# A change to a kernel

A Trainium2 kernel in Tile. Each change is traced through the code before it is run; then its result is given, and at the end why.

## The inputs

From the reference program:

~~~python
D_MODEL = 1024
BATCH = 1
SEQ = 2048
DEPTH = 2
DEC_BATCH = 1
DEC_SEQ = 512
PAST_LEN = 128
MIX_WIDTH = D_MODEL
POOL_WIDTH = MIX_WIDTH // 2
ATTN_WIDTH = MIX_WIDTH - POOL_WIDTH
POOL_WINDOWS = (2, 4, 8, 16)
N_POOL_GROUPS = len(POOL_WINDOWS)
POOL_GROUP_DIM = POOL_WIDTH // N_POOL_GROUPS
DIFF_HEAD_DIM = 64
N_HEADS = ATTN_WIDTH // (2 * DIFF_HEAD_DIM)
V_HEAD_DIM = 2 * DIFF_HEAD_DIM
ROPE_THETA = 10000.0
Q_BLOCK = 128
NORM_EPS = 1e-6
SUBLN_EPS = 1e-5
IN_WIDTH = 2 * POOL_WIDTH + 4 * ATTN_WIDTH
SPLIT_POINTS = (POOL_WIDTH, 2 * POOL_WIDTH, 2 * POOL_WIDTH + ATTN_WIDTH,
                2 * POOL_WIDTH + 2 * ATTN_WIDTH, 2 * POOL_WIDTH + 3 * ATTN_WIDTH)
kernel_name = "hybrid_pool_diffattn_encoder"
_drawn_inputs = setup_inputs
def setup_inputs(seed: int = 0) -> dict:
    key = jax.random.key(seed)
    ks = jax.random.split(key, 14)
    f32 = jnp.float32
    return {
        "x_prompt": jax.random.normal(ks[0], (BATCH, SEQ, D_MODEL), f32),
        "x_sample": jax.random.normal(ks[1], (DEC_BATCH, DEC_SEQ, D_MODEL), f32),
        "pre_norm_g": 1.0 + 0.02 * jax.random.normal(ks[2], (DEPTH, D_MODEL), f32),
        "w_in": jax.random.normal(ks[3], (DEPTH, D_MODEL, IN_WIDTH), f32) * D_MODEL ** -0.5,
        "pool_w": jax.random.normal(ks[4], (DEPTH, N_POOL_GROUPS, POOL_GROUP_DIM, POOL_GROUP_DIM), f32) * POOL_GROUP_DIM ** -0.5,
        "pool_scale": 1.0 + 0.02 * jax.random.normal(ks[5], (DEPTH, POOL_WIDTH), f32),
        "lambda_q1": 0.1 * jax.random.normal(ks[6], (DEPTH, DIFF_HEAD_DIM), f32),
        "lambda_k1": 0.1 * jax.random.normal(ks[7], (DEPTH, DIFF_HEAD_DIM), f32),
        "lambda_q2": 0.1 * jax.random.normal(ks[8], (DEPTH, DIFF_HEAD_DIM), f32),
        "lambda_k2": 0.1 * jax.random.normal(ks[9], (DEPTH, DIFF_HEAD_DIM), f32),
        "subln_g": 1.0 + 0.02 * jax.random.normal(ks[10], (DEPTH, V_HEAD_DIM), f32),
        "w_out": jax.random.normal(ks[11], (DEPTH, MIX_WIDTH, D_MODEL), f32) * MIX_WIDTH ** -0.5,
        "post_norm_g": 1.0 + 0.02 * jax.random.normal(ks[12], (DEPTH, D_MODEL), f32),
    }
def setup_inputs(seed=0):
    import zlib
    import numpy as np
    out = dict(_drawn_inputs(seed))
    spreads = {}
    factors = {'pool_scale': 3.444, 'lambda_q2': 2.851, 'subln_g': 3.72, 'post_norm_g': 2.752}
    for name, (base, spread) in spreads.items():
        noise = np.random.default_rng([zlib.crc32(name.encode()), seed]).standard_normal(out[name].shape)
        drawn = base * np.exp(spread * noise) if base else spread * noise
        out[name] = __import__('jax').numpy.asarray(drawn.astype(out[name].dtype))
    for name, factor in factors.items():
        out[name] = (out[name] * factor).astype(out[name].dtype)
    return out
~~~

## The kernel

This version passes the check below.

~~~python
import math
from contextlib import ExitStack
import numpy as np
import concourse.bass as bass
import concourse.tile as tile
from concourse import mybir
from concourse._compat import with_exitstack
from concourse.masks import make_identity
F32 = mybir.dt.float32
F32R = mybir.dt.float32r
BF16 = mybir.dt.bfloat16
AF = mybir.ActivationFunctionType
ALU = mybir.AluOpType
AX = mybir.AxisListType
PSUM = bass.MemoryType.PSUM
DRAM = bass.MemoryType.DRAM
P = 128
D = 1024
KT = D // P
DEPTH = 2
H = 4
DH = 64
GROUPS = 4
WINDOWS = (2, 4, 8, 16)
NORM_EPS = 1e-6
SUBLN_EPS = 1e-5
TB = 512
QB = 256
HALO = 8
COLS = {"u": 0, "zp": 512, "q": 1024, "k": 1536, "v": 2048, "za": 2560}
KINDS = ("k", "v", "q", "za", "zp", "u")
def f32(ap):
    return ap.bitcast(F32)
@with_exitstack
def trunk_kernel(ctx: ExitStack, tc: tile.TileContext, a, outs):
    nc = tc.nc
    streams = [
        dict(n="p", S=2048, x=a["x_prompt"], y=outs[0]),
        dict(n="s", S=512, x=a["x_sample"], y=outs[1]),
    ]
    const = ctx.enter_context(tc.tile_pool(name="const", bufs=1))
    small = ctx.enter_context(tc.tile_pool(name="small", bufs=6))
    dram = ctx.enter_context(tc.tile_pool(name="dram", bufs=1, space=DRAM))
    psum = ctx.enter_context(tc.tile_pool(name="psum", bufs=1, space=PSUM))
    BANKS = {"sc": 5, "tr": 1, "ot": 1, "mm": 1}
    def bank(tag):
        return psum.tile([P, TB], F32, name=tag, bufs=BANKS[tag])
    def sbuf(name, bufs, side="left"):
        return tc.tile_pool(name=name, bufs=bufs, side=side, reuse_waits="tile")
    ident = const.tile([P, P], F32, name="ident")
    make_identity(nc, ident)
    ones = const.tile([P, 2], F32, name="ones")
    nc.vector.memset(ones, 1.0)
    mhalf = const.tile([P, 8], F32, name="mhalf")
    nc.vector.memset(mhalf, -0.5)
    efix = const.tile([P, GROUPS, 2 * HALO], F32, name="efix")
    nc.sync.dma_start(efix, a["efix"])
    for st in streams:
        n, S = st["n"], st["S"]
        st["rstat"] = const.tile([P, S // P, H], F32, name=f"rstat_{n}")
        st["ks"] = [[dram.tile([P, 2, S], F32, name=f"ks_{n}{i}{x}") for x in range(2)] for i in range(2)]
        st["qs"] = [[dram.tile([P, 2, S], F32, name=f"qs_{n}{i}{x}") for x in range(2)] for i in range(2)]
        st["vs"] = [[dram.tile([P, S // P, P], F32, name=f"vs_{n}{h}{i}") for i in range(2)] for h in range(H)]
        st["gs"] = [dram.tile([P, S], F32, name=f"gs_{n}{h}") for h in range(H)]
        st["zs"] = [dram.tile([P, S], F32, name=f"zs_{n}{g}") for g in range(GROUPS)]
        st["us"] = [dram.tile([P, S], F32, name=f"us_{n}{g}") for g in range(GROUPS)]
        st["ms"] = [dram.tile([P, 2, S], F32, name=f"ms_{n}{h}") for h in range(H)]
        st["xs"] = dram.tile([S, D], F32, name=f"xs_{n}")
    pr, sa = streams
    def split(hi, lo, src, hi_eng, lo_eng):
        if hi_eng is nc.scalar:
            nc.scalar.activation(hi, src, AF.Copy)
        elif hi_eng is nc.gpsimd:
            nc.gpsimd.tensor_scalar(hi, src, 1.0, 0.0, op0=ALU.mult, op1=ALU.add)
        else:
            nc.vector.tensor_copy(hi, src)
        lo_eng.tensor_tensor(lo, src, f32(hi), op=ALU.subtract)
    def layer_consts(l):
        lam_init = 0.8 - 0.6 * math.exp(-0.3 * l)
        c = {}
        c["gpre"] = const.tile([P, D], F32, name="gpre")
        nc.sync.dma_start(c["gpre"], a["pre_norm_g"][l : l + 1, :].to_broadcast([P, D]))
        lt = const.tile([P, 4, DH], F32, name="lt")
        for i, k in enumerate(("lambda_q1", "lambda_k1", "lambda_q2", "lambda_k2")):
            nc.sync.dma_start(lt[:, i, :], a[k][l : l + 1, :].to_broadcast([P, DH]))
        prod = const.tile([P, 2, DH], F32, name="prod")
        nc.vector.tensor_tensor(prod, lt[:, 0::2, :], lt[:, 1::2, :], op=ALU.mult)
        dots = const.tile([P, 2], F32, name="dots")
        nc.vector.reduce_sum(dots, prod, axis=AX.X)
        ex = const.tile([P, 2], F32, name="ex")
        nc.scalar.activation(ex, dots, AF.Exp)
        nlam = const.tile([P, 1], F32, name="nlam")
        nc.vector.tensor_tensor(nlam, ex[:, 1:2], ex[:, 0:1], op=ALU.subtract)
        nc.vector.tensor_scalar(nlam, nlam, -lam_init, None, op0=ALU.add)
        c["nlam"] = nlam
        sg = const.tile([P, 1], F32, name="sg")
        nc.sync.dma_start(sg, a["subln_g"][l, :].rearrange("(p o) -> p o", o=1))
        nc.vector.tensor_scalar(sg, sg, 0.5 * (1.0 - lam_init), None, op0=ALU.mult)
        c["sg"] = sg
        psc = const.tile([P, GROUPS], F32, name="psc")
        nc.sync.dma_start(psc, a["pool_scale"][l, :].rearrange("(g p) -> p g", p=P))
        nc.vector.tensor_scalar(psc, psc, 0.5, None, op0=ALU.mult)
        c["psc"] = psc
        pwr = const.tile([P, GROUPS, P], F32, name="pwr")
        nc.sync.dma_start(pwr, a["pool_w"][l].rearrange("g c d -> c g d"))
        c["pwh"] = const.tile([P, GROUPS, P], F32R, name="pwh")
        c["pwl"] = const.tile([P, GROUPS, P], F32R, name="pwl")
        split(c["pwh"], c["pwl"], pwr, nc.gpsimd, nc.gpsimd)
        return c
    def norm_block(l, c, st, tb, p, tag):
        src = st["x"] if l == 0 else st["xs"]
        hi = p["ht"].tile([P, KT, TB], F32R, name="hth")
        lo = p["ht"].tile([P, KT, TB], F32R, name="htl")
        cs = p["ht"].tile([P, 2, TB], F32, name="cs")
        nc.sync.dma_start(cs, a["rope"][:, :, tb * TB : (tb + 1) * TB])
        for t in range(4):
            x = p["x"].tile([P, D], F32, name="xt")
            r0 = tb * TB + t * P
            nc.sync.dma_start(x, src[r0 : r0 + P, :])
            junk = p["x"].tile([P, D], BF16, name="junk", bufs=1)
            ss = small.tile([P, 1], F32, name="ss")
            nc.scalar.activation(junk, x, AF.Square, accum_out=ss)
            nc.vector.tensor_scalar(ss, ss, 1.0 / D, NORM_EPS, op0=ALU.mult, op1=ALU.add)
            rs = small.tile([P, 1], F32, name="rs")
            nc.gpsimd.tensor_tensor(rs, ss, mhalf[:, :1], op=ALU.pow)
            nc.vector.scalar_tensor_tensor(x, x, rs, c["gpre"], op0=ALU.mult, op1=ALU.mult)
            for k0 in (0, 4):
                ps = bank(tag)
                for k in range(4):
                    nc.tensor.transpose(ps[:, k * P : (k + 1) * P], x[:, (k0 + k) * P : (k0 + k + 1) * P], ident)
                dst = (slice(None), slice(k0, k0 + 4), slice(t * P, (t + 1) * P))
                split(hi[dst], lo[dst], ps.rearrange("p (k n) -> p k n", k=4), nc.scalar, nc.vector)
        return hi, lo, cs
    def load_w(l, j, p):
        hs, ls = [], []
        for half in range(2):
            ks = slice(4 * half, 4 * half + 4)
            raw = p["wr"].tile([P, 4, 256], F32, name="wr")
            nc.sync.dma_start(raw, a["w_in"][l, j, :, ks, :])
            wh = p["w"].tile([P, 4, 256], F32R, name="wh")
            wl = p["w"].tile([P, 4, 256], F32R, name="wl")
            split(wh, wl, raw, nc.gpsimd, nc.gpsimd)
            hs.append(wh)
            ls.append(wl)
        return hs, ls
    def project(st, tb, kind, pair, w, ht, p, tag):
        wh, wl = w
        hh, hl, cs = ht
        sl = slice(tb * TB, (tb + 1) * TB)
        if kind == "v":
            for t2 in range(2):
                ps = bank(tag)
                for j in range(2):
                    ts = slice((2 * t2 + j) * P, (2 * t2 + j + 1) * P)
                    for k in range(KT):
                        for i, (h, m) in enumerate(((hh, wh), (hl, wh), (hh, wl))):
                            nc.tensor.matmul(ps[:, j * 256 : (j + 1) * 256], lhsT=h[:, k, ts], rhs=m[k // 4][:, k % 4, :], start=k + i == 0, stop=k == KT - 1 and i == 2)
                hl2 = p["t"].tile([P, 2, TB], F32R, name="hl")
                split(hl2[:, 0], hl2[:, 1], ps, nc.scalar, nc.vector)
                t0 = tb * 4 + 2 * t2
                for hh2 in range(2):
                    for i in range(2):
                        nc.sync.dma_start(
                            st["vs"][2 * pair + hh2][i][:, t0 : t0 + 2, :],
                            f32(hl2[:, i]).rearrange("p (j h n) -> p j h n", j=2, h=2)[:, :, hh2, :],
                        )
            return
        raws = []
        for sub in range(2):
            ps = bank(tag)
            ns = slice(sub * P, (sub + 1) * P)
            for k in range(KT):
                for i, (m, h) in enumerate(((wh, hh), (wh, hl), (wl, hh))):
                    nc.tensor.matmul(ps, lhsT=m[k // 4][:, k % 4, ns], rhs=h[:, k, :], start=k + i == 0, stop=k == KT - 1 and i == 2)
            h = 2 * pair + sub
            if kind == "u":
                o = p["t"].tile([P, TB], F32, name="ra")
                nc.scalar.activation(o, ps, AF.Copy)
                nc.sync.dma_start(st["us"][h][:, sl], o)
            elif kind in ("za", "zp"):
                th = p["t"].tile([P, TB], F32, name="rb")
                nc.scalar.activation(th, ps, AF.Tanh, scale=0.5)
                o = p["t"].tile([P, TB], F32, name="ra")
                nc.vector.scalar_tensor_tensor(o, th, 1.0, ps, op0=ALU.add, op1=ALU.mult)
                nc.sync.dma_start(st["gs" if kind == "za" else "zs"][h][:, sl], o)
            else:
                r = p["t"].tile([P, TB], F32, name="ra" if sub == 0 else "rb")
                nc.scalar.activation(r, ps, AF.Copy, scale=DH**-0.5 if kind == "q" else 1.0)
                raws.append(r)
        if kind in ("q", "k"):
            dst = st["qs" if kind == "q" else "ks"][pair]
            for x, (r1, r2, op) in enumerate(((raws[0], raws[1], ALU.subtract), (raws[1], raws[0], ALU.add))):
                t1 = p["t"].tile([P, TB], F32, name="t1")
                t2 = p["t"].tile([P, TB], F32, name="t2")
                nc.vector.tensor_tensor(t1, r1, cs[:, 0, :], op=ALU.mult)
                nc.vector.tensor_tensor(t2, r2, cs[:, 1, :], op=ALU.mult)
                nc.vector.tensor_tensor(t1, t1, t2, op=op)
                hl2 = p["t"].tile([P, 2, TB], F32R, name="hl")
                split(hl2[:, 0], hl2[:, 1], t1, nc.scalar, nc.vector)
                nc.sync.dma_start(dst[x][:, :, sl], f32(hl2))
    def project_group(l, blocks, hts, pools, tag):
        for kind in KINDS:
            for pair in range(2):
                w = load_w(l, 2 * KINDS.index(kind) + pair, pools[0])
                for (st, tb), ht, p in zip(blocks, hts, pools):
                    project(st, tb, kind, pair, w, ht, p, tag)
    def attention(c, p):
        def scores(S, ks, q, qt, m):
            nch = S // TB
            es_ = [p["e"].tile([P, 2 * TB], F32, name=f"e{m}", bufs=5 if m == 0 else 3) for _ in range((nch + 1) // 2)]
            mx = small.tile([P, 4], F32, name="mx")
            z = small.tile([P, 4], F32, name=f"zc{m}")
            ts = slice(qt * P, (qt + 1) * P)
            pss = []
            for ch in range(nch):
                ps = bank("sc")
                kk = ks[m][:, ch * TB : (ch + 1) * TB]
                nc.tensor.matmul(ps, lhsT=q[:, m, 0, ts], rhs=kk, start=True, stop=False)
                nc.tensor.matmul(ps, lhsT=q[:, m, 1, ts], rhs=kk, start=False, stop=True)
                nc.vector.reduce_max(mx[:, ch : ch + 1], ps, axis=AX.X)
                pss.append(ps)
            nm = small.tile([P, 1], F32, name="nm")
            nc.vector.tensor_reduce(nm, mx[:, :nch], axis=AX.X, op=ALU.max, negate=True)
            for ch in range(nch):
                nc.scalar.activation(es_[ch // 2][:, ch % 2 * TB : (ch % 2 + 1) * TB], pss[ch], AF.Exp, bias=nm, accum_out=z[:, ch : ch + 1])
            return es_, z
        def combine(S, e0, z0c, e1, z1c, z0):
            nch = S // TB
            z1 = small.tile([P, 1], F32, name="z1")
            nc.vector.reduce_sum(z0, z0c[:, :nch], axis=AX.X)
            nc.vector.reduce_sum(z1, z1c[:, :nch], axis=AX.X)
            nc.vector.reciprocal(z1, z1)
            nco = small.tile([P, 1], F32, name="nco")
            nc.vector.tensor_scalar(nco, z1, z0, c["nlam"], op0=ALU.mult, op1=ALU.mult)
            n = min(S, 2 * TB)
            for x0, x1 in zip(e0, e1):
                nc.gpsimd.tensor_scalar(x1[:, :n], x1[:, :n], nco, 0.0, op0=ALU.mult, op1=ALU.add)
                nc.gpsimd.tensor_tensor(x0[:, :n], x0[:, :n], x1[:, :n], op=ALU.add)
        def av(st, es_, vs, ot, unit):
            nkt = st["S"] // P
            ps = bank("tr").rearrange("p (j n) -> p j n", j=2)
            for j in range(2):
                kt = 2 * unit + j
                for qt in range(2):
                    nc.tensor.transpose(ps[:, j, qt * P : (qt + 1) * P], es_[qt][kt // 8][:, kt % 8 * P : (kt % 8 + 1) * P], ident)
            hi = p["at"].tile([P, 2, QB], F32R, name="ath")
            lo = p["at"].tile([P, 2, QB], F32R, name="atl")
            split(hi, lo, ps, nc.scalar, nc.vector)
            for j in range(2):
                kt = 2 * unit + j
                for i, (v, at) in enumerate(((vs[0], hi), (vs[0], lo), (vs[1], hi))):
                    nc.tensor.matmul(ot, lhsT=v[:, kt, :], rhs=at[:, j, :], start=kt + i == 0, stop=kt == nkt - 1 and i == 2)
        def finish(st, h, qb, ot, z0):
            qs = slice(qb * QB, (qb + 1) * QB)
            g = p["o"].tile([P, QB], F32, name="g")
            nc.sync.dma_start(g, st["gs"][h][:, qs])
            sq = p["o"].tile([P, QB], F32, name="sq")
            nc.scalar.activation(sq, ot, AF.Square)
            mt = p["o"].tile([P, QB], F32, name="mt")
            nc.vector.scalar_tensor_tensor(mt, ot, c["sg"], g, op0=ALU.mult, op1=ALU.mult)
            hl = p["o"].tile([P, 2, QB], F32R, name="ml")
            split(hl[:, 0], hl[:, 1], mt, nc.vector, nc.vector)
            nc.sync.dma_start(st["ms"][h][:, :, qs], f32(hl))
            ps = bank("tr")
            for qt in range(2):
                nc.tensor.matmul(ps[:, qt : qt + 1], lhsT=sq[:, qt * P : (qt + 1) * P], rhs=ones[:, 0:1], start=True, stop=True)
            v = small.tile([P, 2], F32, name="v")
            nc.vector.tensor_tensor(v, z0, z0, op=ALU.mult)
            nc.vector.tensor_scalar(v, v, SUBLN_EPS, None, op0=ALU.mult)
            nc.vector.scalar_tensor_tensor(v, ps[:, 0:2], 1.0 / P, v, op0=ALU.mult, op1=ALU.add)
            nc.gpsimd.tensor_tensor(st["rstat"][:, 2 * qb : 2 * qb + 2, h], v, mhalf[:, :2], op=ALU.pow)
        def drain(prev, done, upto):
            while done < upto:
                av(*prev["av"], done)
                done += 1
            return done
        def run(st, h, prev):
            S = st["S"]
            nkt = S // P
            ks, vs = [], []
            r0 = h % 2 * 64
            for m in range(2):
                t = p["kv"].tile([P, 2048], F32R, name="ks")
                for hl in range(2):
                    for x in range(2):
                        o = hl * 64 + x * 32
                        nc.sync.dma_start(f32(t[o : o + 32, :S]), st["ks"][h // 2][x][r0 + m * 32 : r0 + m * 32 + 32, hl, :])
                ks.append(t)
            for i in range(2):
                t = p["kv"].tile([P, 16, P], F32R, name="v")
                nc.sync.dma_start(f32(t[:, :nkt, :]), st["vs"][h][i])
                vs.append(t)
            for qb in range(S // QB):
                q = p["q"].tile([P, 2, 2, QB], F32R, name="q")
                for half in range(2):
                    for x in range(2):
                        o = half * 64 + x * 32
                        for m in range(2):
                            nc.sync.dma_start(
                                f32(q[o : o + 32, m]),
                                st["qs"][h // 2][x][r0 + m * 32 : r0 + m * 32 + 32, :, qb * QB : (qb + 1) * QB],
                            )
                z0 = small.tile([P, 2], F32, name="z0")
                es_ = []
                n_units = prev["units"] if prev else 0
                done = 0
                for qt in range(2):
                    e0, z0c = scores(S, ks, q, qt, 0)
                    if prev:
                        done = drain(prev, done, (2 * qt + 1) * n_units // 4)
                    e1, z1c = scores(S, ks, q, qt, 1)
                    combine(S, e0, z0c, e1, z1c, z0[:, qt : qt + 1])
                    if prev:
                        done = drain(prev, done, (2 * qt + 2) * n_units // 4)
                    es_.append(e0)
                if prev:
                    finish(*prev["fin"])
                ot = bank("ot")[:, :QB]
                prev = dict(units=nkt // 2, av=(st, es_, vs, ot), fin=(st, h, qb, ot, z0))
            return prev
        def attend(st, prev=None):
            for h in range(H):
                prev = run(st, h, prev)
            return prev
        def close(prev):
            drain(prev, 0, prev["units"])
            finish(*prev["fin"])
        return attend, close
    def load_wout(l, p):
        wh = p["wo"].tile([P, KT, D], F32R, name="woh")
        wl = p["wo"].tile([P, KT, D], F32R, name="wol")
        for k in range(KT):
            raw = p["wor"].tile([P, D], F32, name="wor")
            nc.sync.dma_start(raw, a["w_out"][l, k * P : (k + 1) * P, :])
            split(wh[:, k, :], wl[:, k, :], raw, nc.gpsimd, nc.gpsimd)
        return wh, wl
    def phase3(l, c, wh, wl):
        with ExitStack() as es:
            m_p = es.enter_context(sbuf("m", 2))
            u_p = es.enter_context(sbuf("u", 2))
            y_p = es.enter_context(sbuf("y", 2))
            gpost = y_p.tile([P, D], F32, name="gpost", bufs=1)
            nc.sync.dma_start(gpost, a["post_norm_g"][l : l + 1, :].to_broadcast([P, D]))
            def pool_block(st, tb, mh, ml):
                S = st["S"]
                for g, w in enumerate(WINDOWS):
                    u = u_p.tile([P, TB + 2 * HALO], F32, name="u")
                    lo_t, hi_t = tb * TB - HALO, (tb + 1) * TB + HALO
                    a0, a1 = max(lo_t, 0), min(hi_t, S)
                    if a0 > lo_t:
                        nc.vector.memset(u[:, :HALO], 0.0)
                    if a1 < hi_t:
                        nc.vector.memset(u[:, TB + HALO :], 0.0)
                    nc.sync.dma_start(u[:, a0 - lo_t : a1 - lo_t], st["us"][g][:, a0:a1])
                    z = u_p.tile([P, TB], F32, name="z")
                    nc.sync.dma_start(z, st["zs"][g][:, tb * TB : (tb + 1) * TB])
                    j0, cur, step = HALO - w // 2, u, 1
                    while step < w:
                        n = TB + w - 2 * step
                        nx = u_p.tile([P, TB + 2 * HALO], F32, name=f"s{step}", bufs=1)
                        nc.gpsimd.tensor_tensor(nx[:, j0 : j0 + n], cur[:, j0 : j0 + n], cur[:, j0 + step : j0 + step + n], op=ALU.add)
                        cur, step = nx, 2 * step
                    if a0 > lo_t:
                        nc.vector.tensor_tensor(cur[:, j0 : j0 + HALO], cur[:, j0 : j0 + HALO], efix[:, g, :HALO], op=ALU.mult)
                    if a1 < hi_t:
                        e0 = j0 + TB - HALO
                        nc.vector.tensor_tensor(cur[:, e0 : e0 + HALO], cur[:, e0 : e0 + HALO], efix[:, g, HALO:], op=ALU.mult)
                    df = u_p.tile([P, TB], F32, name="df")
                    nc.vector.scalar_tensor_tensor(df, cur[:, j0 : j0 + TB], 1.0 / w, u[:, HALO : HALO + TB], op0=ALU.mult, op1=ALU.subtract)
                    dhi = u_p.tile([P, TB], F32R, name="dhi")
                    dlo = u_p.tile([P, TB], F32R, name="dlo")
                    split(dhi, dlo, df, nc.scalar, nc.vector)
                    ps = bank("tr")
                    for i, (pw, d) in enumerate(((c["pwh"], dhi), (c["pwh"], dlo), (c["pwl"], dhi))):
                        nc.tensor.matmul(ps, lhsT=pw[:, g, :], rhs=d, start=i == 0, stop=i == 2)
                    mx = u_p.tile([P, TB], F32, name="mx", bufs=1)
                    nc.vector.scalar_tensor_tensor(mx, ps, c["psc"][:, g : g + 1], z, op0=ALU.mult, op1=ALU.mult)
                    split(mh[:, g, :], ml[:, g, :], mx, nc.scalar, nc.vector)
            def token_tile(st, tb, t, mh, ml):
                r0 = tb * TB + t * P
                ts = slice(t * P, (t + 1) * P)
                src = st["x"] if l == 0 else st["xs"]
                x = y_p.tile([P, D], F32, name="xr")
                nc.sync.dma_start(x, src[r0 : r0 + P, :])
                y = y_p.tile([P, D], F32, name="y")
                for nh in range(2):
                    ns = slice(nh * 512, (nh + 1) * 512)
                    ps = bank("sc")
                    for g in range(GROUPS):
                        for i, (m, w) in enumerate(((mh, wh), (ml, wh), (mh, wl))):
                            nc.tensor.matmul(ps, lhsT=m[:, g, ts], rhs=w[:, g, ns], start=g + i == 0, stop=g == GROUPS - 1 and i == 2)
                    nc.scalar.activation(y[:, ns], ps, AF.Copy)
                    for h in range(H):
                        ps = bank("sc")
                        for i, (m, w) in enumerate(((mh, wh), (ml, wh), (mh, wl))):
                            nc.tensor.matmul(ps, lhsT=m[:, GROUPS + h, ts], rhs=w[:, GROUPS + h, ns], start=i == 0, stop=i == 2)
                        nc.vector.scalar_tensor_tensor(y[:, ns], ps, st["rstat"][:, r0 // P, h : h + 1], y[:, ns], op0=ALU.mult, op1=ALU.add)
                junk = y_p.tile([P, D], BF16, name="junk")
                ss = small.tile([P, 1], F32, name="sy")
                nc.scalar.activation(junk, y, AF.Square, accum_out=ss)
                nc.vector.tensor_scalar(ss, ss, 1.0 / D, NORM_EPS, op0=ALU.mult, op1=ALU.add)
                rs = small.tile([P, 1], F32, name="ry")
                nc.gpsimd.tensor_tensor(rs, ss, mhalf[:, :1], op=ALU.pow)
                nc.vector.scalar_tensor_tensor(y, y, rs, gpost, op0=ALU.mult, op1=ALU.mult)
                nc.gpsimd.tensor_tensor(y, y, x, op=ALU.add)
                dst = st["y"] if l == DEPTH - 1 else st["xs"]
                nc.sync.dma_start(dst[r0 : r0 + P, :], y)
            for st in streams:
                for tb in range(st["S"] // TB):
                    mh = m_p.tile([P, KT, TB], F32R, name="mh")
                    ml = m_p.tile([P, KT, TB], F32R, name="ml")
                    sl = slice(tb * TB, (tb + 1) * TB)
                    for h in range(H):
                        nc.sync.dma_start(f32(mh[:, GROUPS + h, :]), st["ms"][h][:, 0, sl])
                        nc.sync.dma_start(f32(ml[:, GROUPS + h, :]), st["ms"][h][:, 1, sl])
                    pool_block(st, tb, mh, ml)
                    for t in range(4):
                        token_tile(st, tb, t, mh, ml)
    def open_pools(es, side, **spec):
        return {k: es.enter_context(sbuf(f"{k}_{side}", b, side)) for k, b in spec.items()}
    for l in range(DEPTH):
        c = layer_consts(l)
        right = ExitStack()
        pr_ = open_pools(right, "right", w=3, wr=2, x=2, t=1, ht=1)
        with ExitStack() as es:
            pl = dict(pr_, **open_pools(es, "left", ht=2, t=2))
            px = dict(pl, ht=pr_["ht"])
            for tbs, pools in (((0, 1), (pl, pl)), ((2, 3), (px, pl))):
                hts = [norm_block(l, c, pr, tb, p, "tr") for tb, p in zip(tbs, pools)]
                project_group(l, [(pr, tb) for tb in tbs], hts, pools, "sc")
        left = ExitStack()
        pa = open_pools(left, "left", kv=3, q=2, e=3, at=2, o=1)
        attend, close = attention(c, pa)
        prev = attend(pr)
        hts = [norm_block(l, c, sa, 0, pr_, "mm")]
        project_group(l, [(sa, 0)], hts, [pr_], "mm")
        right.close()
        right = ExitStack()
        po = open_pools(right, "right", wo=1, wor=1)
        wo = load_wout(l, po)
        close(attend(sa, prev))
        left.close()
        phase3(l, c, *wo)
        right.close()
def rope_table(S):
    pos = np.arange(S, dtype=np.float32)
    inv = np.float32(10000.0) ** (-np.arange(0, DH, 2, dtype=np.float32) / np.float32(DH))
    ang = (pos[:, None] * inv[None, :]).astype(np.float32).astype(np.float64)
    t = np.stack([np.cos(ang).T, np.sin(ang).T], axis=1).astype(np.float32)
    return np.tile(t, (4, 1, 1))
def lay_w_in(w):
    cols = []
    for kind in KINDS:
        for pair in range(2):
            idx = COLS[kind] + pair * 256 + np.arange(256)
            if kind in ("q", "k"):
                idx = idx.reshape(4, 2, 32).transpose(1, 0, 2).reshape(-1)
            cols.append(idx)
    w = w[:, :, np.concatenate(cols)].reshape(DEPTH, KT, P, 12, 256)
    return w.transpose(0, 3, 2, 1, 4)
def edge_table():
    t = np.ones((P, GROUPS, 2 * HALO), np.float32)
    for g, w in enumerate(WINDOWS):
        for i in range(w // 2):
            t[:, g, i] = np.float32(w) / np.float32(i + w // 2)
        for i in range(1, w // 2):
            t[:, g, 2 * HALO - i] = np.float32(w) / np.float32(i + w // 2)
    return t
_INS = [
    "x_prompt", "x_sample", "pre_norm_g", "w_in", "pool_w", "pool_scale", "lambda_q1", "lambda_k1",
    "lambda_q2", "lambda_k2", "subln_g", "w_out", "post_norm_g",
]
def kernel(**inputs):
    import concourse.bacc as _bacc
    import concourse.tile as _tile
    from concourse.bass_utils import run_bass_kernel_spmd as _run
    nc = _bacc.Bacc("TRN2", target_bir_lowering=False, num_devices=1)
    arrays, args = {}, {}
    def add(name, arr):
        arr = np.ascontiguousarray(arr)
        arrays[f"in_{name}"] = arr
        args[name] = nc.dram_tensor(f"in_{name}", arr.shape, mybir.dt.from_np(arr.dtype), kind="ExternalInput").ap()
    for name in _INS:
        arr = np.asarray(inputs[name])
        if name in ("x_prompt", "x_sample"):
            arr = arr[0]
        if name == "w_in":
            arr = lay_w_in(arr)
        add(name, arr)
    add("rope", rope_table(2048))
    add("efix", edge_table())
    outs = [
        nc.dram_tensor(f"out_{n}", (s, D), F32, kind="ExternalOutput").ap() for n, s in (("p", 2048), ("s", 512))
    ]
    with _tile.TileContext(nc) as tc:
        trunk_kernel(tc, args, outs)
    r = _run(nc, [arrays], core_ids=[0])
    return tuple(r.results[0][f"out_{n}"][None] for n in ("p", "s"))
~~~

## The check

Each version is built for the chip and then run in the instruction-level simulator with its race detector on. The run must end, and the outputs must be finite and agree with the reference within bounds. A version can fail by a data race, a semaphore race, a deadlock, NaN or inf, wrong values, a read of memory that it has not written, or a refusal by the build. The simulator fills memory that was never written with NaN and refuses most reads of bytes that still belong to an earlier tile. Tile gives a tile its slot at its first write; tiles of one tag take their slots in the order in which the code first writes them, while other ready work may be reordered; a deadlock over slots is found when the kernel is built.

## Change 1, to the kernel above

~~~diff
--- before.py
+++ after.py
@@ -117,6 +117,7 @@
             x = p["x"].tile([P, D], F32, name="xt")
             r0 = tb * TB + t * P
             nc.sync.dma_start(x, src[r0 : r0 + P, :])
+            yield
             junk = p["x"].tile([P, D], BF16, name="junk", bufs=1)
             ss = small.tile([P, 1], F32, name="ss")
             nc.scalar.activation(junk, x, AF.Square, accum_out=ss)
@@ -129,22 +130,18 @@
                 for k in range(4):
                     nc.tensor.transpose(ps[:, k * P : (k + 1) * P], x[:, (k0 + k) * P : (k0 + k + 1) * P], ident)
                 dst = (slice(None), slice(k0, k0 + 4), slice(t * P, (t + 1) * P))
+                yield
                 split(hi[dst], lo[dst], ps.rearrange("p (k n) -> p k n", k=4), nc.scalar, nc.vector)
+                yield
         return hi, lo, cs
-    def load_w(l, j, p):
-        hs, ls = [], []
-        for half in range(2):
-            ks = slice(4 * half, 4 * half + 4)
-            raw = p["wr"].tile([P, 4, 256], F32, name="wr")
-            nc.sync.dma_start(raw, a["w_in"][l, j, :, ks, :])
-            wh = p["w"].tile([P, 4, 256], F32R, name="wh")
-            wl = p["w"].tile([P, 4, 256], F32R, name="wl")
-            split(wh, wl, raw, nc.gpsimd, nc.gpsimd)
-            hs.append(wh)
-            ls.append(wl)
-        return hs, ls
-    def project(st, tb, kind, pair, w, ht, p, tag):
-        wh, wl = w
+    def load_w(l, j, half, p):
+        raw = p["wr"].tile([P, 4, 256], F32, name="wr")
+        nc.sync.dma_start(raw, a["w_in"][l, j, :, 4 * half : 4 * half + 4, :])
+        wh = p["w"].tile([P, 4, 256], F32R, name="wh")
+        wl = p["w"].tile([P, 4, 256], F32R, name="wl")
+        split(wh, wl, raw, nc.gpsimd, nc.gpsimd)
+        return wh, wl
+    def project(st, tb, kind, pair, w, ht, p, tag, halfway):
         hh, hl, cs = ht
         sl = slice(tb * TB, (tb + 1) * TB)
         if kind == "v":
@@ -153,10 +150,16 @@
                 for j in range(2):
                     ts = slice((2 * t2 + j) * P, (2 * t2 + j + 1) * P)
                     for k in range(KT):
-                        for i, (h, m) in enumerate(((hh, wh), (hl, wh), (hh, wl))):
-                            nc.tensor.matmul(ps[:, j * 256 : (j + 1) * 256], lhsT=h[:, k, ts], rhs=m[k // 4][:, k % 4, :], start=k + i == 0, stop=k == KT - 1 and i == 2)
+                        for i, (h, m) in enumerate(((hh, 0), (hl, 0), (hh, 1))):
+                            nc.tensor.matmul(ps[:, j * 256 : (j + 1) * 256], lhsT=h[:, k, ts], rhs=w[k // 4][m][:, k % 4, :], start=k + i == 0, stop=k == KT - 1 and i == 2)
+                            if (3 * k + i) % 2:
+                                yield
+                        if t2 and j and k == 3:
+                            halfway()
+                yield
                 hl2 = p["t"].tile([P, 2, TB], F32R, name="hl")
                 split(hl2[:, 0], hl2[:, 1], ps, nc.scalar, nc.vector)
+                yield
                 t0 = tb * 4 + 2 * t2
                 for hh2 in range(2):
                     for i in range(2):
@@ -170,22 +173,29 @@
             ps = bank(tag)
             ns = slice(sub * P, (sub + 1) * P)
             for k in range(KT):
-                for i, (m, h) in enumerate(((wh, hh), (wh, hl), (wl, hh))):
-                    nc.tensor.matmul(ps, lhsT=m[k // 4][:, k % 4, ns], rhs=h[:, k, :], start=k + i == 0, stop=k == KT - 1 and i == 2)
+                for i, (m, h) in enumerate(((0, hh), (0, hl), (1, hh))):
+                    nc.tensor.matmul(ps, lhsT=w[k // 4][m][:, k % 4, ns], rhs=h[:, k, :], start=k + i == 0, stop=k == KT - 1 and i == 2)
+                    yield
+                if sub and k == 3:
+                    halfway()
             h = 2 * pair + sub
             if kind == "u":
                 o = p["t"].tile([P, TB], F32, name="ra")
                 nc.scalar.activation(o, ps, AF.Copy)
                 nc.sync.dma_start(st["us"][h][:, sl], o)
+                yield
             elif kind in ("za", "zp"):
                 th = p["t"].tile([P, TB], F32, name="rb")
                 nc.scalar.activation(th, ps, AF.Tanh, scale=0.5)
                 o = p["t"].tile([P, TB], F32, name="ra")
+                yield
                 nc.vector.scalar_tensor_tensor(o, th, 1.0, ps, op0=ALU.add, op1=ALU.mult)
                 nc.sync.dma_start(st["gs" if kind == "za" else "zs"][h][:, sl], o)
+                yield
             else:
                 r = p["t"].tile([P, TB], F32, name="ra" if sub == 0 else "rb")
                 nc.scalar.activation(r, ps, AF.Copy, scale=DH**-0.5 if kind == "q" else 1.0)
+                yield
                 raws.append(r)
         if kind in ("q", "k"):
             dst = st["qs" if kind == "q" else "ks"][pair]
@@ -193,139 +203,210 @@
                 t1 = p["t"].tile([P, TB], F32, name="t1")
                 t2 = p["t"].tile([P, TB], F32, name="t2")
                 nc.vector.tensor_tensor(t1, r1, cs[:, 0, :], op=ALU.mult)
+                yield
                 nc.vector.tensor_tensor(t2, r2, cs[:, 1, :], op=ALU.mult)
+                yield
                 nc.vector.tensor_tensor(t1, t1, t2, op=op)
+                yield
                 hl2 = p["t"].tile([P, 2, TB], F32R, name="hl")
                 split(hl2[:, 0], hl2[:, 1], t1, nc.scalar, nc.vector)
+                yield
                 nc.sync.dma_start(dst[x][:, :, sl], f32(hl2))
     def project_group(l, blocks, hts, pools, tag):
-        for kind in KINDS:
-            for pair in range(2):
-                w = load_w(l, 2 * KINDS.index(kind) + pair, pools[0])
-                for (st, tb), ht, p in zip(blocks, hts, pools):
-                    project(st, tb, kind, pair, w, ht, p, tag)
-    def attention(c, p):
-        def scores(S, ks, q, qt, m):
-            nch = S // TB
-            es_ = [p["e"].tile([P, 2 * TB], F32, name=f"e{m}", bufs=5 if m == 0 else 3) for _ in range((nch + 1) // 2)]
-            mx = small.tile([P, 4], F32, name="mx")
-            z = small.tile([P, 4], F32, name=f"zc{m}")
-            ts = slice(qt * P, (qt + 1) * P)
-            pss = []
-            for ch in range(nch):
-                ps = bank("sc")
-                kk = ks[m][:, ch * TB : (ch + 1) * TB]
-                nc.tensor.matmul(ps, lhsT=q[:, m, 0, ts], rhs=kk, start=True, stop=False)
-                nc.tensor.matmul(ps, lhsT=q[:, m, 1, ts], rhs=kk, start=False, stop=True)
-                nc.vector.reduce_max(mx[:, ch : ch + 1], ps, axis=AX.X)
-                pss.append(ps)
-            nm = small.tile([P, 1], F32, name="nm")
-            nc.vector.tensor_reduce(nm, mx[:, :nch], axis=AX.X, op=ALU.max, negate=True)
-            for ch in range(nch):
-                nc.scalar.activation(es_[ch // 2][:, ch % 2 * TB : (ch % 2 + 1) * TB], pss[ch], AF.Exp, bias=nm, accum_out=z[:, ch : ch + 1])
-            return es_, z
-        def combine(S, e0, z0c, e1, z1c, z0):
-            nch = S // TB
+        jobs = [(kind, pair) for kind in KINDS for pair in range(2)]
+        nxt = [load_w(l, 0, half, pools[0]) for half in range(2)]
+        for j, (kind, pair) in enumerate(jobs):
+            w, nxt = nxt, []
+            more = j + 1 < len(jobs)
+            if more:
+                nxt.append(load_w(l, j + 1, 0, pools[0]))
+            for n, ((st, tb), ht, p) in enumerate(zip(blocks, hts, pools)):
+                last = more and n == len(blocks) - 1
+                yield from project(st, tb, kind, pair, w, ht, p, tag, lambda: nxt.append(load_w(l, j + 1, 1, pools[0])) if last else None)
+    def attention(c, p, sts, fill):
+        EH = 2 * TB
+        def load_head(st, h):
+            S = st["S"]
+            r0 = h % 2 * 64
+            n = min(S, EH)
+            ks = [[], []]
+            vs = [[], []]
+            for m in range(2):
+                for c0 in range(0, S, n):
+                    t = p["kv"].tile([P, EH], F32R, name="ks", bufs=5)
+                    for hl in range(2):
+                        for x in range(2):
+                            o = hl * 64 + x * 32
+                            nc.sync.dma_start(f32(t[o : o + 32, :n]), st["ks"][h // 2][x][r0 + m * 32 : r0 + m * 32 + 32, hl, c0 : c0 + n])
+                    ks[m].append(t)
+            for c0 in range(0, S, n):
+                for i in range(2):
+                    t = p["kv"].tile([P, 8, P], F32R, name="v", bufs=4)
+                    nc.sync.dma_start(f32(t[:, : n // P, :]), st["vs"][h][i][:, c0 // P : (c0 + n) // P, :])
+                    vs[i].append(t)
+            return ks, vs
+        def load_q(st, h, qb):
+            r0 = h % 2 * 64
+            q = p["q"].tile([P, 2, 2, QB], F32R, name="q")
+            for half in range(2):
+                for x in range(2):
+                    o = half * 64 + x * 32
+                    for m in range(2):
+                        nc.sync.dma_start(
+                            f32(q[o : o + 32, m]),
+                            st["qs"][h // 2][x][r0 + m * 32 : r0 + m * 32 + 32, :, qb * QB : (qb + 1) * QB],
+                        )
+            return q
+        def score(s, ch):
+            ps = bank("sc")
+            q, m = s["b"]["q"], s["m"]
+            ts = slice(s["qt"] * P, (s["qt"] + 1) * P)
+            kk = s["b"]["ks"][m][ch // 2][:, ch % 2 * TB : (ch % 2 + 1) * TB]
+            nc.tensor.matmul(ps, lhsT=q[:, m, 0, ts], rhs=kk, start=True, stop=False)
+            nc.tensor.matmul(ps, lhsT=q[:, m, 1, ts], rhs=kk, start=False, stop=True)
+            s["ps"].append(ps)
+        def peak(s, ch):
+            if ch == 0:
+                s["mx"] = small.tile([P, 4], F32, name="mx")
+            nc.vector.reduce_max(s["mx"][:, ch : ch + 1], s["ps"][ch], axis=AX.X)
+            if ch == s["nch"] - 1:
+                s["nm"] = small.tile([P, 1], F32, name="nm")
+                nc.vector.tensor_reduce(s["nm"], s["mx"][:, : s["nch"]], axis=AX.X, op=ALU.max, negate=True)
+        def expo(s, ch):
+            m = s["m"]
+            if ch == 0:
+                s["z"] = small.tile([P, 4], F32, name=f"zc{m}")
+            if ch % 2 == 0:
+                s["e"].append(p["e"].tile([P, EH], F32, name=f"e{m}", bufs=8 if m == 0 else 3))
+            dst = s["e"][ch // 2][:, ch % 2 * TB : (ch % 2 + 1) * TB]
+            nc.scalar.activation(dst, s["ps"][ch], AF.Exp, bias=s["nm"], accum_out=s["z"][:, ch : ch + 1])
+        def combine(b, qt):
+            s0, s1 = b["sets"][2 * qt], b["sets"][2 * qt + 1]
+            nch = s0["nch"]
+            z0 = b["z0"][:, qt : qt + 1]
             z1 = small.tile([P, 1], F32, name="z1")
-            nc.vector.reduce_sum(z0, z0c[:, :nch], axis=AX.X)
-            nc.vector.reduce_sum(z1, z1c[:, :nch], axis=AX.X)
+            nc.vector.reduce_sum(z0, s0["z"][:, :nch], axis=AX.X)
+            nc.vector.reduce_sum(z1, s1["z"][:, :nch], axis=AX.X)
             nc.vector.reciprocal(z1, z1)
             nco = small.tile([P, 1], F32, name="nco")
             nc.vector.tensor_scalar(nco, z1, z0, c["nlam"], op0=ALU.mult, op1=ALU.mult)
-            n = min(S, 2 * TB)
-            for x0, x1 in zip(e0, e1):
+            n = min(b["st"]["S"], EH)
+            for x0, x1 in zip(s0["e"], s1["e"]):
                 nc.gpsimd.tensor_scalar(x1[:, :n], x1[:, :n], nco, 0.0, op0=ALU.mult, op1=ALU.add)
                 nc.gpsimd.tensor_tensor(x0[:, :n], x0[:, :n], x1[:, :n], op=ALU.add)
-        def av(st, es_, vs, ot, unit):
-            nkt = st["S"] // P
+        def flip(b, unit):
             ps = bank("tr").rearrange("p (j n) -> p j n", j=2)
+            if 2 * unit % 8 == 6 or 2 * unit + 2 == b["st"]["S"] // P:
+                live[0] -= 2
             for j in range(2):
                 kt = 2 * unit + j
                 for qt in range(2):
-                    nc.tensor.transpose(ps[:, j, qt * P : (qt + 1) * P], es_[qt][kt // 8][:, kt % 8 * P : (kt % 8 + 1) * P], ident)
+                    e = b["sets"][2 * qt]["e"]
+                    nc.tensor.transpose(ps[:, j, qt * P : (qt + 1) * P], e[kt // 8][:, kt % 8 * P : (kt % 8 + 1) * P], ident)
             hi = p["at"].tile([P, 2, QB], F32R, name="ath")
             lo = p["at"].tile([P, 2, QB], F32R, name="atl")
+            return ps, hi, lo
+        def flip_split(t):
+            ps, hi, lo = t
             split(hi, lo, ps, nc.scalar, nc.vector)
+        def values(b, unit, t):
+            _, hi, lo = t
+            nkt = b["st"]["S"] // P
+            if unit == 0:
+                b["ot"] = bank("ot")
             for j in range(2):
                 kt = 2 * unit + j
-                for i, (v, at) in enumerate(((vs[0], hi), (vs[0], lo), (vs[1], hi))):
-                    nc.tensor.matmul(ot, lhsT=v[:, kt, :], rhs=at[:, j, :], start=kt + i == 0, stop=kt == nkt - 1 and i == 2)
-        def finish(st, h, qb, ot, z0):
+                for i, (v, at) in enumerate(((0, hi), (0, lo), (1, hi))):
+                    nc.tensor.matmul(b["ot"][:, :QB], lhsT=b["vs"][v][kt // 8][:, kt % 8, :], rhs=at[:, j, :], start=kt + i == 0, stop=kt == nkt - 1 and i == 2)
+            if unit == nkt // 2 - 1:
+                finish(b)
+        def finish(b):
+            st, h, qb, ot = b["st"], b["h"], b["qb"], b["ot"]
             qs = slice(qb * QB, (qb + 1) * QB)
-            g = p["o"].tile([P, QB], F32, name="g")
-            nc.sync.dma_start(g, st["gs"][h][:, qs])
             sq = p["o"].tile([P, QB], F32, name="sq")
-            nc.scalar.activation(sq, ot, AF.Square)
+            nc.scalar.activation(sq, ot[:, :QB], AF.Square)
             mt = p["o"].tile([P, QB], F32, name="mt")
-            nc.vector.scalar_tensor_tensor(mt, ot, c["sg"], g, op0=ALU.mult, op1=ALU.mult)
+            nc.vector.scalar_tensor_tensor(mt, ot[:, :QB], c["sg"], b["g"], op0=ALU.mult, op1=ALU.mult)
             hl = p["o"].tile([P, 2, QB], F32R, name="ml")
             split(hl[:, 0], hl[:, 1], mt, nc.vector, nc.vector)
             nc.sync.dma_start(st["ms"][h][:, :, qs], f32(hl))
-            ps = bank("tr")
             for qt in range(2):
-                nc.tensor.matmul(ps[:, qt : qt + 1], lhsT=sq[:, qt * P : (qt + 1) * P], rhs=ones[:, 0:1], start=True, stop=True)
+                nc.tensor.matmul(ot[:, QB + qt : QB + qt + 1], lhsT=sq[:, qt * P : (qt + 1) * P], rhs=ones[:, 0:1], start=True, stop=True)
             v = small.tile([P, 2], F32, name="v")
-            nc.vector.tensor_tensor(v, z0, z0, op=ALU.mult)
+            nc.vector.tensor_tensor(v, b["z0"], b["z0"], op=ALU.mult)
             nc.vector.tensor_scalar(v, v, SUBLN_EPS, None, op0=ALU.mult)
-            nc.vector.scalar_tensor_tensor(v, ps[:, 0:2], 1.0 / P, v, op0=ALU.mult, op1=ALU.add)
+            nc.vector.scalar_tensor_tensor(v, ot[:, QB : QB + 2], 1.0 / P, v, op0=ALU.mult, op1=ALU.add)
             nc.gpsimd.tensor_tensor(st["rstat"][:, 2 * qb : 2 * qb + 2, h], v, mhalf[:, :2], op=ALU.pow)
-        def drain(prev, done, upto):
-            while done < upto:
-                av(*prev["av"], done)
-                done += 1
-            return done
-        def run(st, h, prev):
-            S = st["S"]
-            nkt = S // P
-            ks, vs = [], []
-            r0 = h % 2 * 64
-            for m in range(2):
-                t = p["kv"].tile([P, 2048], F32R, name="ks")
-                for hl in range(2):
-                    for x in range(2):
-                        o = hl * 64 + x * 32
-                        nc.sync.dma_start(f32(t[o : o + 32, :S]), st["ks"][h // 2][x][r0 + m * 32 : r0 + m * 32 + 32, hl, :])
-                ks.append(t)
-            for i in range(2):
-                t = p["kv"].tile([P, 16, P], F32R, name="v")
-                nc.sync.dma_start(f32(t[:, :nkt, :]), st["vs"][h][i])
-                vs.append(t)
-            for qb in range(S // QB):
-                q = p["q"].tile([P, 2, 2, QB], F32R, name="q")
-                for half in range(2):
-                    for x in range(2):
-                        o = half * 64 + x * 32
-                        for m in range(2):
-                            nc.sync.dma_start(
-                                f32(q[o : o + 32, m]),
-                                st["qs"][h // 2][x][r0 + m * 32 : r0 + m * 32 + 32, :, qb * QB : (qb + 1) * QB],
-                            )
-                z0 = small.tile([P, 2], F32, name="z0")
-                es_ = []
-                n_units = prev["units"] if prev else 0
-                done = 0
-                for qt in range(2):
-                    e0, z0c = scores(S, ks, q, qt, 0)
-                    if prev:
-                        done = drain(prev, done, (2 * qt + 1) * n_units // 4)
-                    e1, z1c = scores(S, ks, q, qt, 1)
-                    combine(S, e0, z0c, e1, z1c, z0[:, qt : qt + 1])
-                    if prev:
-                        done = drain(prev, done, (2 * qt + 2) * n_units // 4)
-                    es_.append(e0)
-                if prev:
-                    finish(*prev["fin"])
-                ot = bank("ot")[:, :QB]
-                prev = dict(units=nkt // 2, av=(st, es_, vs, ot), fin=(st, h, qb, ot, z0))
-            return prev
-        def attend(st, prev=None):
-            for h in range(H):
-                prev = run(st, h, prev)
-            return prev
-        def close(prev):
-            drain(prev, 0, prev["units"])
-            finish(*prev["fin"])
-        return attend, close
+        def blocks():
+            for st in sts:
+                if st is sa:
+                    fill(10**9)
+                nch = st["S"] // TB
+                for h in range(H):
+                    ks, vs = load_head(st, h)
+                    for qb in range(st["S"] // QB):
+                        b = dict(st=st, h=h, qb=qb, ks=ks, vs=vs, q=load_q(st, h, qb), sets=[])
+                        b["z0"] = small.tile([P, 2], F32, name="z0")
+                        b["g"] = p["o"].tile([P, QB], F32, name="g", bufs=2)
+                        nc.sync.dma_start(b["g"], st["gs"][h][:, qb * QB : (qb + 1) * QB])
+                        for qt in range(2):
+                            for m in range(2):
+                                b["sets"].append(dict(b=b, qt=qt, m=m, nch=nch, ps=[], e=[]))
+                        jobs = [(s, ch) for s in b["sets"] for ch in range(nch)]
+                        for i in range(0, len(jobs), 4):
+                            yield jobs[i : i + 4]
+        units, flipped = [], []
+        pend, ready = [], []
+        step = 0
+        def start_unit():
+            if units and units[0][0] <= step:
+                _, b, u = units.pop(0)
+                t = flip(b, u)
+                flip_split(t)
+                flipped.append((b, u, t))
+        def end_unit():
+            if flipped:
+                values(*flipped.pop(0))
+        src = blocks()
+        nxt = next(src)
+        live = [0]
+        while True:
+            jobs = nxt if live[0] + sum(s["m"] == 0 and ch % 2 == 0 for s, ch in nxt) <= 8 else []
+            if jobs:
+                live[0] += sum(s["m"] == 0 and ch % 2 == 0 for s, ch in jobs)
+                nxt = None
+            if not nxt and not jobs and not pend and not ready and not units and not flipped:
+                break
+            for j in range(4):
+                if j < len(jobs):
+                    score(*jobs[j])
+                if j < len(pend):
+                    expo(*pend[j])
+                fill(1)
+                if j == 0:
+                    end_unit()
+                    fill(1)
+                    for b, qt in ready:
+                        combine(b, qt)
+                        if qt == 1:
+                            n = b["st"]["S"] // QB
+                            units.extend((step + 1, b, u) for u in range(n))
+                    ready = []
+                if j < len(jobs):
+                    peak(*jobs[j])
+                if j == 1 or j == 3:
+                    start_unit()
+                    fill(1)
+                if j == 2:
+                    end_unit()
+                    fill(1)
+            for s, ch in pend:
+                if s["m"] == 1 and ch == s["nch"] - 1:
+                    ready.append((s["b"], s["qt"]))
+            pend = jobs
+            step += 1
+            if nxt is None:
+                nxt = next(src, [])
     def load_wout(l, p):
         wh = p["wo"].tile([P, KT, D], F32R, name="woh")
         wl = p["wo"].tile([P, KT, D], F32R, name="wol")
@@ -418,6 +499,10 @@
                         token_tile(st, tb, t, mh, ml)
     def open_pools(es, side, **spec):
         return {k: es.enter_context(sbuf(f"{k}_{side}", b, side)) for k, b in spec.items()}
+    ORDERED = {mybir.EngineType.PE, mybir.EngineType.Activation, mybir.EngineType.DVE, mybir.EngineType.Pool}
+    def run_all(gen):
+        for _ in gen:
+            pass
     for l in range(DEPTH):
         c = layer_consts(l)
         right = ExitStack()
@@ -425,20 +510,30 @@
         with ExitStack() as es:
             pl = dict(pr_, **open_pools(es, "left", ht=2, t=2))
             px = dict(pl, ht=pr_["ht"])
-            for tbs, pools in (((0, 1), (pl, pl)), ((2, 3), (px, pl))):
-                hts = [norm_block(l, c, pr, tb, p, "tr") for tb, p in zip(tbs, pools)]
-                project_group(l, [(pr, tb) for tb in tbs], hts, pools, "sc")
+            def prompt():
+                for tbs, pools in (((0, 1), (pl, pl)), ((2, 3), (px, pl))):
+                    hts = []
+                    for tb, p in zip(tbs, pools):
+                        hts.append((yield from norm_block(l, c, pr, tb, p, "tr")))
+                    yield from project_group(l, [(pr, tb) for tb in tbs], hts, pools, "sc")
+            run_all(prompt())
+        def sample():
+            ht = yield from norm_block(l, c, sa, 0, pr_, "mm")
+            yield from project_group(l, [(sa, 0)], [ht], [pr_], "mm")
+        filler = sample()
+        def fill(n):
+            for _ in range(n):
+                if next(filler, 1):
+                    break
         left = ExitStack()
-        pa = open_pools(left, "left", kv=3, q=2, e=3, at=2, o=1)
-        attend, close = attention(c, pa)
-        prev = attend(pr)
-        hts = [norm_block(l, c, sa, 0, pr_, "mm")]
-        project_group(l, [(sa, 0)], hts, [pr_], "mm")
+        pa = open_pools(left, "left", kv=1, q=2, e=1, at=2, o=1)
+        with tc.manual_schedule(engines=ORDERED):
+            attention(c, pa, (pr, sa), fill)
+        run_all(filler)
         right.close()
         right = ExitStack()
         po = open_pools(right, "right", wo=1, wor=1)
         wo = load_wout(l, po)
-        close(attend(sa, prev))
         left.close()
         phase3(l, c, *wo)
         right.close()
~~~

### Trace

1. Hunks in order.
 - `norm_block` becomes a generator. `load_w` loads one half per call (tags `wr`, `wh`, `wl`). `project` indexes `w[k // 4][m]`, yields between matmuls and calls `halfway()`.
 - `project_group` prefetches the next job's weights.
 - `attention` is rewritten as a step pipeline. Tags: `ks` 5 slots of 4 KiB, `v` 4 of 4 KiB, `e0` 8, `e1` 3, `g` 2. Banks: `sc` 5, and `tr`, `ot`, `mm` 1 each. The row sum of squares moves from `tr` into `ot[:, QB:QB+2]`.
 - The layer loop adds `sample()`, `fill` and `manual_schedule` over PE, Activation, DVE and Pool. `load_wout` comes after all attention.

2. Are the weight halves in the right order, and do three slots suffice? `nxt` starts as [half 0, half 1] of job 0. In job j, half 0 of j+1 takes slot 3. Half 1 of j+1 needs the slot of half 0 of job j. It is written in `halfway()`, after `if sub and k == 3`, or `if t2 and j and k == 3` for v, and only where `last` holds. By then the last block has issued its k=0..3 matmuls of the last sub, and k=4..7 use `w[1]`. Half 0 of j+2 comes at the start of job j+1, after every read of half 1 of j. At job 11 `more` is false and nothing is loaded. The lambda reads `nxt`, `j` and `last` at call time, inside the same trip. Both order and count hold.

3. Does `fill` advance and end correctly? A bare `yield` makes `next(filler, 1)` return None, so the loop goes on; exhaustion gives 1 and breaks. Before any sample head, `if st is sa: fill(10**9)` exhausts it, so every write of sample `ks`, `qs`, `vs`, `gs` is traced before `load_head` reads it. In the filler the `t` tags have one slot: each next `t1` is first written after `split` read the old one, and `ra`/`rb` after both rotations read them. The `mm` bank is read by its split or activation before the next `bank(tag)` is written.

4. Score banks. A prompt step is one set of 4 chunks. Step 0 takes banks 0–3. In step 1 `score(0)` takes bank 4, then `expo(pend[0])` frees bank 0 for `score(1)`, and so on; the last trip is the same. `nm` came from `peak` at ch 3 of the previous step, ahead of its `expo`. A sample step is 4 sets of one chunk, where `ch == s["nch"] - 1` is true at ch 0, so four `nm` exist. Each new one follows one `expo`, so 4 of 6 slots are live. This closes.

5. Can `e0` ask for a ninth slot under a fixed engine order? A prompt block adds 2 for qt 0 and 2 for qt 1. Flips of units 3 and 7 each subtract 2; at unit 7 the `or` still subtracts once. A sample block adds 1+1, and unit 1 subtracts 2. The count rises before the score, while the slot is taken a step later in `expo`, so `<= 8` is conservative. The decrement stands just above its transposes, but the next test is at the top of the next step, after them. With two prompt blocks at 8, the older has both sets scored, its units queue, and unit 3 brings the count to 6. A blocked `jobs` leaves `nxt` intact, so the loop progresses.

6. `e1`: a prompt set takes 2 of 3, and `combine` at j=0 of the next step precedes the next m=1 `expo`. In a sample step the first `expo` is m=0, then `combine` frees the two old tiles before `pend[1]` takes another. `zc0` reaches 3. `z0` is first written in `combine`; `e0` bounds combined unflipped blocks to 4, plus one awaiting `values`, under 6.

7. Units: `b["st"]["S"] // QB` is 8 for the prompt (16 key tiles) and 2 for the sample (4), matching `nkt // 2`. Flips occur at j=1 and 3, values at j=2 and the next j=0, so one `ath`/`atl` pair is outstanding, against 2 slots. The `tr` tile is read by its split before the next flip. `ot` is first written at unit 0, after the previous `finish` has been issued.

8. Does the statistic in `ot` spoil the result? `start=True` at column 256 clears bits over the whole bank, not data, as the Trainium skill's PSUM page states. The `ot[:, :QB]` group has stopped by then, and the second start leaves column 256's data intact. ScalarE and VectorE read the bank before those matmuls; Tile serializes same-bank pairs on different engines. The final VectorE op has one PSUM input, `ot[:, QB : QB + 2]`, with `v` in SBUF, which is legal.

9. K and V reuse, the likeliest deadlock. Head h+1's four `v` DMAs are traced before head h's last values, and those values follow scores of h+1 on PE. If SP kept trace order, q of h+1 would sit behind `v` and a cycle would form. `ORDERED` leaves SP out, so ready q and g loads may pass the waiting `v` loads. `ks` needs only earlier scores: one slot is free and the others follow head h's issued scores. `g` for block b+2 waits for `finish(b)`, which needs only its own g. The first values of h+1 come after the last of h. No cycle follows.

10. Indices: `c0` is 0 and 1024 for the prompt and 0 for the sample, with n=512. `kt // 8, kt % 8` reaches tile 1, row 7, and the sample stops at row 3. `combine` touches `:n`, all written by `expo`. The v DMA covers `n // P` rows. No unwritten byte is read.

11. Space at the attention stage. Left: ks 20480, v 16384, e0 32768, e1 12288, q 8192, at 8192, o 6144 = 104448. Right: w 24576, wr 8192, x 10240, t 12288, ht 36864 = 92160. Const: ident 512, ones and mhalf 64, efix 256, rstat 320, gpre 4096, lt 1024, prod 512, five small ones 160, pool weights 6144 = 13088. Small: 12 tags × 6 × 32 = 2304. The total is 212000 against 212992, 1024 above the old 210976. It fits by 992 bytes, if the approximate 208 KiB is exact. PSUM is 5+1+1+1 = 8 banks.

12. Weighing. No certain fault was found. The riskiest new access is head h+1's `v` load into slots that the last block of head h still reads; it closes on `ORDERED` omitting SP together with the per-tile release. What remains is the thin space margin and `manual_schedule`, whose details are not printed. The forecast is that the run ends with right values.

Verdict before the run: it passes the check (chance of passing: 80 in 100).

### Result

The version passed the check.

## Why change 1 passed

A near version deadlocked:

~~~text
DeadlockException: Deadlock detected!
Tile sg_17454 (needed by I-17455, InstDMACopy from kernel.py::97) is waiting for a slot of tag 'sg' (without tag= or offset=, a tile's tag is its name) of pool 'const' (bufs=1); all of that tag's slots are held by sg_161.
Tile psc_17457 (needed by I-17458, InstDMACopy from kernel.py::101) is waiting for a slot of tag 'psc' (without tag= or offset=, a tile's tag is its name) of pool 'const' (bufs=1); all of that tag's slots are held by psc_164.
[cut]
~~~

From that version to this one:

~~~diff
--- before.py
+++ after.py
@@ -278,5 +278,5 @@
                 s["z"] = small.tile([P, 4], F32, name=f"zc{m}")
             if ch % 2 == 0:
-                s["e"].append(p["e"].tile([P, EH], F32, name=f"e{m}", bufs=7 if m == 0 else 4))
+                s["e"].append(p["e"].tile([P, EH], F32, name=f"e{m}", bufs=8 if m == 0 else 3))
             dst = s["e"][ch // 2][:, ch % 2 * TB : (ch % 2 + 1) * TB]
             nc.scalar.activation(dst, s["ps"][ch], AF.Exp, bias=s["nm"], accum_out=s["z"][:, ch : ch + 1])
@@ -297,4 +297,6 @@
         def flip(b, unit):
             ps = bank("tr").rearrange("p (j n) -> p j n", j=2)
+            if 2 * unit % 8 == 6 or 2 * unit + 2 == b["st"]["S"] // P:
+                live[0] -= 2
             for j in range(2):
                 kt = 2 * unit + j
@@ -367,7 +369,12 @@
                 values(*flipped.pop(0))
         src = blocks()
+        nxt = next(src)
+        live = [0]
         while True:
-            jobs = next(src, [])
-            if not jobs and not pend and not ready and not units and not flipped:
+            jobs = nxt if live[0] + sum(s["m"] == 0 and ch % 2 == 0 for s, ch in nxt) <= 8 else []
+            if jobs:
+                live[0] += sum(s["m"] == 0 and ch % 2 == 0 for s, ch in jobs)
+                nxt = None
+            if not nxt and not jobs and not pend and not ready and not units and not flipped:
                 break
             for j in range(4):
@@ -384,6 +391,5 @@
                         if qt == 1:
                             n = b["st"]["S"] // QB
-                            lag = 2 if n > 2 else 1
-                            units.extend((step + lag, b, u) for u in range(n))
+                            units.extend((step + 1, b, u) for u in range(n))
                     ready = []
                 if j < len(jobs):
@@ -400,4 +406,6 @@
             pend = jobs
             step += 1
+            if nxt is None:
+                nxt = next(src, [])
     def load_wout(l, p):
         wh = p["wo"].tile([P, KT, D], F32R, name="woh")
~~~

The easiest break is the `e0` ring under the fixed order. Let block b start scoring at step 4b. Its last combine is at step 4b+5, and block b+1 takes `e0` tiles at 4b+5 and 4b+7. In the near version `lag = 2` starts b's units at 4b+7. There `expo` of chunk 2, at j=2, asks for an eighth tile of `bufs=7`: b holds four and b+1 three. Release needs b's unit 3. Unit 1's split sits behind that `expo` on Activation, and unit 2's flip needs the single `tr` bank which that split frees. This closes the cycle.

The message names only `sg` and `psc` of the next layer, waiting on `sg_161` and `psc_164`; the rest is cut. They are likely downstream, since the stalled layer still needs its constants. The cause comes from the code.

Here `bufs=8` holds that tile, and `units.extend((step + 1, b, u) for u in range(n))` puts unit 3 at 4b+7, before block b+2 asks at 4b+9. Sample blocks take two tiles every step: the third would ask for a ninth and tenth at j=0 and j=2 of the step whose j=3 flips the last prompt block's unit 3. The test `<= 8` holds it back, with `live[0] -= 2` and the kept `nxt`.

On a chip. No chip run of this version is shown, and a pass in the simulator leaves that open.

The trace in hindsight. The forecast was right. Step 5 decided it, closing the ninth slot on the `<= 8` test. The space sum recounts to 212000 bytes, against 210976 before; the `e1` count of 3 and the unit counts 8 and 2 also hold. Step 12 ranks the `v` load as the riskiest access, while the near run points to `e0`, which step 5 had covered. Steps 9 and 12 rest on behaviour of `manual_schedule` that is not printed: that loads on the sync queue may pass waiting ones. The pass shows that no cycle arose there and that the thin space margin sufficed, not how the loads were ordered.

To carry over. When a software pipeline fixes engine order, count per step the tiles a ring holds against the step whose read releases them, including where block size changes, and check that no instruction needed for that release is issued behind the waiting write.
